# A change to a kernel

A Trainium2 kernel in Tile for eight cores. Each change is traced through the code before it is run; then its result is given, and at the end why.

## The inputs

From the reference program:

~~~python
D_MODEL = 1024
BATCH = 1
SEQ = 256
DEPTH = 2
HEAD_DIM = 64
N_ATTN_HEADS = D_MODEL // HEAD_DIM
N_DIFF_HEADS = N_ATTN_HEADS // 4
DIL_GROUPS = ((128, 1), (512, 4), (2048, 16))
HEADS_PER_DIL = (N_ATTN_HEADS - N_DIFF_HEADS) // len(DIL_GROUPS)
N_DIL_HEADS = HEADS_PER_DIL * len(DIL_GROUPS)
DIL_WIDTH = N_DIL_HEADS * HEAD_DIM
DIFF_QK_DIM = HEAD_DIM // 2
DIFF_QK_WIDTH = N_DIFF_HEADS * 2 * DIFF_QK_DIM
DIFF_V_WIDTH = N_DIFF_HEADS * HEAD_DIM
ATTN_IN_WIDTH = 3 * DIL_WIDTH + 2 * DIFF_QK_WIDTH + DIFF_V_WIDTH
ATTN_SPLITS = [DIL_WIDTH, 2 * DIL_WIDTH, 3 * DIL_WIDTH,
               3 * DIL_WIDTH + DIFF_QK_WIDTH, 3 * DIL_WIDTH + 2 * DIFF_QK_WIDTH]
BLOCK = 128
HGRN_HEADS = 8
HGRN_EXPAND = 128
HGRN_FORGET_DIM = HGRN_HEADS * HGRN_EXPAND
HGRN_VDIM = D_MODEL // HGRN_HEADS
HGRN_CHUNK = 64
HGRN_IN_WIDTH = 2 * HGRN_FORGET_DIM + 2 * D_MODEL
D_FF = 2816
N_EXPERTS = 8
TOP_K = 2
D_FF_EXPERT = 3584
N_EVEN = (DEPTH + 1) // 2
N_ODD = DEPTH // 2
def setup_float32(seed: int = 0) -> dict:
    key = jax.random.key(0)
    ks = iter(jax.random.split(key, 40))
    nrm = lambda shape, scale: jax.random.normal(next(ks), shape, F32) * scale
    gain = lambda shape: 1.0 + nrm(shape, 0.02)
    D, E, O = D_MODEL, N_EVEN, N_ODD
    return {
        "x": nrm((BATCH, SEQ, D), 1.0),
        "attn_norm": gain((E, D)),
        "attn_w_in": nrm((E, D, ATTN_IN_WIDTH), D ** -0.5),
        "dil_q_gain": gain((E, HEAD_DIM)),
        "dil_k_gain": gain((E, HEAD_DIM)),
        "diff_q_gain": gain((E, DIFF_QK_DIM)),
        "diff_k_gain": gain((E, DIFF_QK_DIM)),
        "diff_lambda_q1": nrm((E, DIFF_QK_DIM), 0.1),
        "diff_lambda_k1": nrm((E, DIFF_QK_DIM), 0.1),
        "diff_lambda_q2": nrm((E, DIFF_QK_DIM), 0.1),
        "diff_lambda_k2": nrm((E, DIFF_QK_DIM), 0.1),
        "diff_out_gain": gain((E, HEAD_DIM)),
        "attn_w_out": nrm((E, D, D), D ** -0.5),
        "ffn_norm": gain((E, D)),
        "ffn_w_gate": nrm((E, D, D_FF), D ** -0.5),
        "ffn_w_up": nrm((E, D, D_FF), D ** -0.5),
        "ffn_w_down": nrm((E, D_FF, D), D_FF ** -0.5),
        "hgrn_norm": gain((O, D)),
        "hgrn_w_in": nrm((O, D, HGRN_IN_WIDTH), D ** -0.5),
        "hgrn_lb_logits": nrm((DEPTH, HGRN_FORGET_DIM), 0.5),
        "hgrn_out_gain": gain((O, HGRN_VDIM)),
        "hgrn_w_out": nrm((O, D, D), D ** -0.5),
        "moe_norm": gain((O, D)),
        "moe_w_router": nrm((O, D, N_EXPERTS), D ** -0.5),
        "moe_w_gate": nrm((O, N_EXPERTS, D, D_FF_EXPERT), D ** -0.5),
        "moe_w_up": nrm((O, N_EXPERTS, D, D_FF_EXPERT), D ** -0.5),
        "moe_w_down": nrm((O, N_EXPERTS, D_FF_EXPERT, D), D_FF_EXPERT ** -0.5),
    }
def setup_float32(seed=0):
    import zlib
    import numpy as np
    out = dict(_drawn_inputs(seed))
    spreads = {}
    factors = {'dil_q_gain': 3.86,
     'dil_k_gain': 2.762,
     'diff_q_gain': 3.966,
     'diff_k_gain': 3.127,
     'diff_lambda_q1': 2.787,
     'diff_lambda_k1': 8.0,
     'diff_out_gain': 2.781,
     'hgrn_out_gain': 2.766,
     'ffn_norm': 3.067,
     'moe_norm': 3.418}
    for name, (base, spread) in spreads.items():
        noise = np.random.default_rng([zlib.crc32(name.encode()), seed]).standard_normal(out[name].shape)
        drawn = base * np.exp(spread * noise) if base else spread * noise
        out[name] = __import__('jax').numpy.asarray(drawn.astype(out[name].dtype))
    for name, factor in factors.items():
        out[name] = (out[name] * factor).astype(out[name].dtype)
    return out
def setup_inputs():
    return {k: jnp.asarray(v).astype(jnp.bfloat16) for k, v in setup_float32(0).items()}
~~~

## The kernel

This version passes the check below. Parts that the changes do not touch are left out, as marked.

~~~python
import contextlib
import math
import numpy as np
import ml_dtypes
import concourse.bass as bass
from concourse import mybir
from concourse.kernels.custom_comms.mesh import tile_mesh_allgather_device, tile_mesh_alltoall_device
F32 = mybir.dt.float32
F16 = mybir.dt.float16
BF = mybir.dt.bfloat16
I32 = mybir.dt.int32
U16 = mybir.dt.uint16
AF = mybir.ActivationFunctionType
ALU = mybir.AluOpType
AX = mybir.AxisListType
ALL = ("core_a", "core_b", "hbm")
RG = [list(range(8))]
EPS = 1e-6
LAM_INIT = 0.8 - 0.6 * math.exp(-0.3 * 0)
def input_shard_spec():
    return {
        "attn_w_out": (None, None, ALL),
# ... lines 23 to 35 left out
BIG = 1e30
# ... lines 37 to 57 left out
    def __init__(self, base, size):
        self.o, self.end = base, base + size
    def __call__(self, nbytes):
        o = self.o
        self.o += (nbytes + 31) // 32 * 32
        assert self.o <= self.end, (self.o, self.end)
        return o
SZ = {F32: 4, F16: 2, BF: 2, I32: 4}
def kernel(tc, ins, outs):
# ... lines 67 to 73 left out
    TOTAL = P_SZ + X_SZ + E1_SZ + E2_SZ + GU_SZ
    bP = Bump(0, P_SZ)
# ... lines 76 to 79 left out
    with tc.sbuf_pool(name="sb", bufs=1) as pool, nc.allow_low_precision("fp16 activations"), nc.allow_non_contiguous_dma("weights"), contextlib.ExitStack() as es, tc.manual_schedule(engines={mybir.EngineType.PE, mybir.EngineType.Activation, mybir.EngineType.DVE, mybir.EngineType.SP}):
        def T(b, name, shape, dt):
            n = SZ[dt]
            for s in shape[1:]:
                n *= s
            return pool.tile(shape, dt, name=name, offset=b(n))
# ... lines 86 to 105 left out
        ssA = [T(bP, f"ssA{i}", [128, 8, 2], F32) for i in range(2)]
# ... lines 107 to 109 left out
        sst = T(bP, "sst", [128, 2], F32)
# ... lines 111 to 155 left out
        def colload(t, c, ap, p0, n):
            g.dma_start(out=t[p0:p0 + n, c:c + 1], in_=ap.rearrange("o d -> d o"))
# ... lines 158 to 179 left out
        def wload(out_, in_, probe, units=4):
            todo.append((out_, in_, probe, units))
        def pump(upto=None, hold=None):
            while todo and (upto is None or issued[0] < upto):
                out_, in_, probe, units = todo.pop(0)
                nc.sync.dma_start(out=out_, in_=in_)
                probes.append((probe, units))
                issued[0] += 1
                while sum(u for _, u in probes) >= 16:
                    nc.sync.value_load(probes.pop(0)[0])
            if hold is not None:
                nc.sync.value_load(hold.bitcast(I32))
# ... lines 192 to 197 left out
        def kload(t, src, n):
            for h in range(4):
                wload(t[:, 2 * h:2 * h + 2, :], src.rearrange("(k p) f -> p k f", p=128)[:, 2 * h:2 * h + 2, :], t[0:1, 2 * h + 1, n - 2:n].bitcast(I32), 3 if n < 512 else 4)
# ... lines 201 to 213 left out
        def load_gu(b):
            pair = []
            for j, src in enumerate((mg, mu)):
                t = pool.tile([128, 8, 512], BF, name=f"wgu{b}_{j}", offset=GU0 + (2 * b + j) * 8192)
                kload(t, src[:, b * 512:(b + 1) * 512], 512)
                pair.append(t)
            wgu.append(pair)
        wdn = []
        def load_dn(n):
            for i in range(len(wdn), len(wdn) + n):
                off = E20 + i * 2048 if i < 12 else E10 + (i - 12) * 2048 if i < 24 else GU0 + (i - 24) * 2048
                t = pool.tile([128, 4, 256], BF, name=f"wdn{i}", offset=off)
                f0, c0 = i % 7 * 512, i // 7 * 256
                wload(t[:], md[f0:f0 + 512, c0:c0 + 256].rearrange("(k p) d -> p k d", p=128), t[0:1, 3, 254:256].bitcast(I32))
                wdn.append(t)
# ... lines 229 to 237 left out
        epsc = T(bP, "epsc", [128, 1], F32)
        v.memset(epsc[:], EPS)
        psW = es.enter_context(tc.psum_pool(name="psW", bufs=1, reuse_waits="tile"))
        wps = psW.tile([128, 256], F32, name="wps")
        def warm(n):
            for _ in range(n):
                nc.tensor.matmul(wps[:], lhsT=wz[:, 0:128], rhs=wz[:], start=True, stop=True)
        def table(func):
            s.activation(tdum[0:1, 1:2], tdum[0:1, 0:1], func)
# ... lines 247 to 250 left out
        with tc.psum_pool(name="psA", bufs=1, reuse_waits="tile") as ps:
# ... lines 252 to 266 left out
            for i in range(2):
                pt = ps.tile([128, 8, 128], BF, name=f"ptx{i}", tag=f"b{i}")
# ... lines 269 to 287 left out
            pq = ps.tile([128, 256], F32, name="pq", tag="b2")
            pk = [ps.tile([128, n], F32, name=f"pk{i}", tag=("b3", "b0", "b1")[i]) for i, n in enumerate((256, 128, 128))]
            pv = [ps.tile([128, 256], F32, name=f"pv{t}", tag=("b4", "b2")[t]) for t in range(2)]
            def proj(o, t, s0, s1, c0, first, last):
                for z, hx in enumerate((hi, lo)):
                    for k in range(8):
                        nc.tensor.matmul(o[:, c0:c0 + (s1 - s0) * 64], lhsT=hx[:, k, t * 128:(t + 1) * 128], rhs=wqkv[:, k, s0:s1, :], start=first and k + z == 0, stop=last and k + z == 8)
                        if s0 == 0 and z == 0:
                            warm(1)
# ... lines 297 to 327 left out
            def gains():
                v.tensor_copy(gqb[0:64, 1:2], gqb[0:64, 0:1])
                v.tensor_copy(gkb[0:64, 1:2], gkb[0:64, 0:1])
                v.tensor_scalar(gcol[:], gqb[:], 0.125, None, ALU.mult)
                v.tensor_copy(gk32[:], gkb[:])
                v.tensor_scalar(gcol[64:128, 1:2], gqb[64:128, 1:2], 32.0 ** -0.5, None, ALU.mult)
                v.tensor_tensor(gcol[:], gcol[:], gk32[:], ALU.mult)
            def mkbias(i):
                v.tensor_scalar(bias[:, i, :], dist[:], par[:, i:i + 1], None, ALU.mult)
            norm(1, pk[0][:], 0, 5, lambda: v.tensor_scalar(dist[:, 128:256], dist[:, 128:256], par[:, 12:13], None, ALU.add))
            qT = T(bA, "qT", [128, 2, 128], F32)
            kT = T(bA, "kT", [128, 2, 256], F32)
            pqT = ps.tile([128, 2, 128], F32, name="pqT", tag="b5")
# ... lines 341 to 348 left out
            for f in (1, 0):
                s.activation(qT[:, f, :], pqT[:, f, :], AF.Copy, scale=gcol[:, f:f + 1])
            table(AF.Exp)
            vlist = [(t, z, k) for t in range(2) for z in range(2) for k in range(8)]
            def vproj(n):
                for t, z, k in vlist[:n]:
                    nc.tensor.matmul(pv[t][:], lhsT=(hi, lo)[z][:, k, t * 128:(t + 1) * 128], rhs=wqkv[:, k, 8:12, :], start=k + z == 0, stop=k + z == 8)
                del vlist[:n]
# ... lines 357 to 359 left out
            pkT = ps.tile([128, 2, 256], F32, name="pkT", tag="b6")
            def vscale(t):
                v.tensor_scalar(vs[:, t, :], pv[t][:], rsx[:, t:t + 1], None, ALU.mult)
# ... lines 363 to 369 left out
            sA = ps.tile([128, 512], F32, name="sA", tag="b0")
            sB = ps.tile([128, 256], F32, name="sB", tag="b3")
            sD = [ps.tile([128, 256], F32, name=f"sD{i}", tag=("b5", "b1")[i]) for i in range(2)]
# ... lines 373 to 379 left out
            for i in range(2):
                v.tensor_tensor_reduce(lamj[:], lamb[:, 2 * i, :], lamb[:, 2 * i + 1, :], 1.0, 0.0, ALU.mult, ALU.add, lam[:, i:i + 1])
            s.activation(lam[:], lam[:], AF.Exp)
            nlam = T(bA, "nlam", [128, 1], F32)
            g.tensor_tensor(nlam[:], lam[:, 1:2], lam[:, 0:1], ALU.subtract)
            g.tensor_scalar(nlam[:], nlam[:], -LAM_INIT, None, ALU.add)
            g.tensor_scalar(docol[64:128, :], dob[64:128, :], 1.0 - LAM_INIT, None, ALU.mult)
            nc.tensor.matmul(sD[0][:], lhsT=qT[64:96, 1, :], rhs=kT[64:96, 1, :], start=True, stop=True)
# ... lines 388 to 395 left out
            Z = T(bA, "Z", [128, 3], F32)
            for i in range(2):
                o = 768 + 256 * i
                v.tensor_tensor_reduce(sc[:, o:o + 256], sD[i][:], bias[:, 3, :], 1.0, -3e38, ALU.add, ALU.max, mx[:, 1 + i:2 + i])
                v.tensor_scalar(mx[:, 1 + i:2 + i], mx[:, 1 + i:2 + i], -1.0, None, ALU.mult)
                s.activation(Pm[:, o:o + 256], sc[:, o:o + 256], AF.Exp, bias=mx[:, 1 + i:2 + i], accum_out=Z[:, 1 + i:2 + i])
            v.tensor_tensor_reduce(sc[:, 512:768], sB[:], bias[:, 2, :], 1.0, -3e38, ALU.add, ALU.max, mx[:, 3:4])
            v.tensor_tensor_reduce(sc[:, 0:512], sA[:], bias[:, 0:2, :].rearrange("p a b -> p (a b)"), 1.0, -3e38, ALU.add, ALU.max, mx[:, 0:1])
            v.tensor_scalar(mx[:, 0:1], mx[:, 0:1], mx[:, 3:4], -1.0, ALU.max, ALU.mult)
            s.activation(vs[:, 0, :], pv[0][:], AF.Copy, scale=rsx[:, 0:1])
            s.activation(Pm[:, 0:768], sc[:, 0:768], AF.Exp, bias=mx[:, 0:1], accum_out=Z[:, 0:1])
            table(AF.Sqrt)
            v.reciprocal(Z[:, 1:3], Z[:, 1:3])
            v.tensor_tensor(Z[:, 2:3], Z[:, 2:3], nlam[:], ALU.mult)
            Pd = T(bA, "Pd", [128, 256], F16)
            v.tensor_scalar(Pd[:], Pm[:, 768:1024], Z[:, 1:2], None, ALU.mult)
            v.scalar_tensor_tensor(Pd[:], Pm[:, 1024:1280], Z[:, 2:3], Pd[:], ALU.mult, ALU.add)
            dg = T(bA, "dg", [128, 128], F16)
            v.reciprocal(Z[:, 0:1], Z[:, 0:1])
            v.tensor_scalar(dg[:], id16[:], Z[:, 0:1], None, ALU.mult)
            vscale(1)
            pp4 = [ps.tile([128, 2, 128], F32, name=f"ppt{b}", tag=("b5", "b1", "b6", "b0")[b]) for b in range(4)]
            PT = T(Bump(hi_off, 4096), "PT", [128, 8, 128], F16)
            pm = [ps.tile([128, 128], F32, name=f"pm{f}", tag=("b3", "b4")[f]) for f in range(2)]
            pm2 = [None]
            pd = ps.tile([128, 128], F32, name="pd", tag="b2")
# ... lines 422 to 424 left out
            def pvm(b):
                f, g2 = b // 2, b % 2
                if b == 2:
                    pm2[0] = ps.tile([128, 128], F32, name="pm2", tag="b0")
                for t in range(2):
                    nc.tensor.matmul((pm2[0] if b == 2 else pm[f])[g2 * 64:(g2 + 1) * 64, :], lhsT=vs[:, t, b * 64:(b + 1) * 64], rhs=PT[:, 2 * b + t, :], start=t == 0, stop=t == 1)
            def ptm(b):
                for t in range(2):
                    o = (0, 512, 256)[b] + t * 128
                    nc.tensor.matmul(pp4[b][:, t, :], lhsT=Pm[:, o:o + 128], rhs=dg[:], start=True, stop=True)
# ... lines 435 to 437 left out
            ptm(0)
            s.activation(PT[:, 0:2, :], pp4[0][:], AF.Copy)
            ptm(1)
            pvm(3)
            s.activation(sqd[64:128, :], pm[1][64:128, :], AF.Square, scale=0.125)
            v.tensor_copy(PT[:, 2:4, :], pp4[1][:])
            nc.tensor.matmul(pd[64:128, :], lhsT=one16[64:128, :], rhs=sqd[64:128, :], start=True, stop=True)
            s.activation(rd[64:128, :], pd[64:128, :], AF.Sqrt, bias=epsc[64:128, :])
            ptm(2)
            s.activation(PT[:, 4:6, :], pp4[2][:], AF.Copy)
            pvm(0)
            pvm(1)
            v.reciprocal(rd[64:128, :], rd[64:128, :])
            v.scalar_tensor_tensor(mixs[64:128, 1, :], pm[1][64:128, :], docol[64:128, :], rd[64:128, :], ALU.mult, ALU.mult)
            pvm(2)
            s.activation(mixs[:, 0, :], pm[0][:], AF.Copy)
            s.activation(mixs[0:64, 1, :], pm2[0][0:64, :], AF.Copy)
            v.tensor_copy(col[:], colb[:])
            v.tensor_copy(idw[:, 128:136], wrb[:])
        pump(23, mixs[0:1, 1, 0:2])
        tile_mesh_allgather_device(tc, hallA[:], mixs[:].rearrange("p f t -> p (f t)"), "R p f -> S p R f", replica_groups=RG, stream="a")
        def send_h(ph_, gc, h, hall, ss_in, upto):
# ... lines 460 to 462 left out
            pr = psS.tile([128, 2], F32, name="pssr", tag="prs")
            for t in range(2):
                nc.tensor.matmul(pr[:, t:t + 1], lhsT=hsq[:, t * 128:(t + 1) * 128], rhs=onesb[:, 0:1], start=True, stop=True)
            s.activation(sst[:], pr[:], AF.Copy)
            pump(upto, sst[0:1, 0:1])
            with tc.collective(replica_groups=RG, shared_outs=[hall[:], ss_in[:]], sems=2, stream="b") as cc:
                i1 = cc.remote_dma_broadcast_einops(hall[:], hgs[:], remote_sem=cc.sems[1], repeat="R p f -> S p R f")
                i0 = cc.remote_dma_broadcast_einops(ss_in[:], sst[:], remote_sem=cc.sems[0], repeat="R p f -> S p R f")
                cc.wait_inc(cc.sems[0], i0, acquire=[ss_in[:]])
                cc.wait_inc(cc.sems[1], i1, acquire=[hall[:]])
        def rstd_token(ss_in):
            v.tensor_reduce(rtok[:], ss_in[:].rearrange("p r t -> p t r"), AX.X, ALU.add)
            s.activation(rtok[:], rtok[:], AF.Sqrt, bias=epsc[:], scale=1.0 / 1024)
            v.reciprocal(rtok[:], rtok[:])
        def bcast_mm(ps_tile, col_, scr):
            v.tensor_copy(scr[:], col_[:].unsqueeze(2).to_broadcast([128, 2, 128]))
            for t in range(2):
                nc.tensor.matmul(ps_tile[:, t * 128:(t + 1) * 128], lhsT=scr[:, t, :], rhs=id32, start=True, stop=True)
        hsq_off = bP.o
        hsq = T(bP, "hsq", [128, 256], BF)
        g2row = T(Bump(hsq_off, 512), "g2row", [128, 128], F32)
        hg32 = hown[0]
        h3t = T(bP, "h3t", [128, 2, 128], F16)
        idp = T(bP, "idp", [128, 2, 128], F16)
        rstd = T(bP, "rstd", [128, 256], F32)
        rtok = T(bP, "rtok", [128, 2], F32)
        rex = T(bP, "rex", [128, 2, 128], F32)
        mm = T(bP, "mm", [128, 96], F32)
        cnti = T(bP, "cnti", [1, 2], I32)
        cntf = T(bP, "cntf", [1, 2], F32)
        sst_ = contextlib.ExitStack()
        psS = sst_.enter_context(tc.psum_pool(name="psS", bufs=1, reuse_waits="tile"))
        if True:
            with tc.psum_pool(name="psO", bufs=1, reuse_waits="tile") as ps:
                po = ps.tile([128, 256], F32, name="po")
# ... lines 498 to 500 left out
                for n in range(8):
                    h, f = n // 2, n % 2
                    nc.tensor.matmul(po[:], lhsT=wo[:, h, f, :], rhs=mixv[:, 2 * h:2 * h + 2, f, :], start=False, stop=n == 7)
                send_h(po, col[:, 0:1], hown[0], hallB, ssA[0], 26)
            for b in range(4, 7):
                load_gu(b)
            with tc.psum_pool(name="psF", bufs=1, reuse_waits="tile") as ps:
                FT = [(0, 128), (128, 128), (256, 96)]
# ... lines 509 to 512 left out
                warm(12)
                rstd_token(ssA[0])
                table(AF.Silu)
                prs = psS.tile([128, 256], F32, name="prs", tag="prs")
                pgt = []
                for i, (f0, fn) in enumerate(FT):
                    pg = [ps.tile([128, 256], F32, name=f"pg{i}{j}", tag=f"g{2 * (i % 2) + j}") for j in range(2)]
                    for j, w in enumerate((wfg, wfu)):
                        for k in range(8):
                            nc.tensor.matmul(pg[j][0:fn, :], lhsT=w[:, k, f0:f0 + fn], rhs=hallB[:, k, :], start=k == 0, stop=k == 7)
                        if i == 0 and j == 0:
                            bcast_mm(prs, rtok, rex)
                            s.activation(rstd[:], prs[:], AF.Copy)
                    t = gu[i % 2]
                    v.tensor_tensor(t[0][0:fn, :], pg[0][0:fn, :], rstd[0:fn, :], ALU.mult)
                    s.activation(sil[i % 2][0:fn, :], t[0][0:fn, :], AF.Silu)
                    v.tensor_tensor(t[1][0:fn, :], pg[1][0:fn, :], rstd[0:fn, :], ALU.mult)
                    v.tensor_tensor(hid[0:fn, i, :], sil[i % 2][0:fn, :], t[1][0:fn, :], ALU.mult)
                snd = T(bE2, "snd", [128, 8, 256], F16)
                pd2 = [ps.tile([128, 2, 256], F32, name=f"pd2{i}", tag=f"g{i}") for i in (2, 3, 0, 1)]
                def fdown(b, i0, i1):
                    for i in range(i0, i1):
                        for j in range(2):
                            f0, fn = FT[i]
                            d = 2 * b + j
                            nc.tensor.matmul(pd2[b][:, j, :], lhsT=wfd[0:fn, i, d * 128:(d + 1) * 128], rhs=hid[0:fn, i, :], start=i == 0 and j == 0, stop=i == 2 and j == 1)
# ... lines 539 to 542 left out
                fdown(1, 2, 3)
                s.activation(snd[:, 2:4, :], pd2[1][:], AF.Copy)
                fdown(2, 0, 3)
                v.tensor_copy(snd[:, 4:6, :], pd2[2][:])
                fdown(3, 0, 3)
                s.activation(snd[:, 6:8, :], pd2[3][:], AF.Copy)
                table(AF.Sqrt)
                pump(41, snd[0:1, 7, 0:2])
                tile_mesh_alltoall_device(tc, hallA[:], snd[:], replica_groups=RG, stream="a")
                load_dn(12)
                pr2 = ps.tile([128, 256], F32, name="pr2", tag="g0")
                nc.tensor.matmul(pr2[:], lhsT=id32, rhs=hown[0][:], start=True, stop=False)
                warm(14)
                for r in range(8):
                    nc.tensor.matmul(pr2[:], lhsT=id16[:], rhs=hallA[:, r, :], start=False, stop=r == 7)
                send_h(pr2, col[:, 1:2], hown[1], hallB, ssA[1], 44)
            with tc.psum_pool(name="psH", bufs=1, reuse_waits="tile") as ps:
                bH = Bump(E10, E1_SZ)
# ... lines 561 to 569 left out
                pg2 = ps.tile([128, 128], F32, name="pg2", tag="t3")
                warm(3)
                nc.tensor.matmul(pg2[:], lhsT=ones32[:], rhs=rex[:, 0, :], start=True, stop=True)
                v.tensor_copy(g2row[:], pg2[:])
                warm(3)
                rstd_token(ssA[1])
                table(AF.Sigmoid)
                s.activation(lb, lbv[:, 0:1], AF.Sigmoid)
                prs = psS.tile([128, 256], F32, name="prs2", tag="prs")
                pp = {a: ps.tile([128, 256], F32, name=f"pp{a}", tag=f"pp{a}") for a in (1, 0, 3)}
# ... lines 580 to 582 left out
                def proj(a):
                    for k in range(8):
                        nc.tensor.matmul(pp[a][:], lhsT=whi[:, k, a, :], rhs=hallB[:, k, :], start=k == 0, stop=k == 7)
                proj(1)
                bcast_mm(prs, rtok, rex)
                v.tensor_copy(raw[1][:], pp[1][:])
                v.tensor_scalar(olb, lb, -1.0, 1.0, ALU.mult, ALU.add)
                v.tensor_scalar(nolb, lb, -1.0, None, ALU.add)
                v.tensor_tensor(nrm[1][:], raw[1][:], prs[:], ALU.mult)
                v.tensor_copy(rstd[:], prs[:])
                proj(0)
                pvh = ps.tile([128, 2, 128], F32, name="pvh", tag="t1")
# ... lines 595 to 602 left out
                G = T(bH, "G", [128, 4, 2, 32], F32)
                R = T(bH, "R", [128, 4, 2, 32], F32)
                s.activation(sig[1][:], nrm[1][:], AF.Sigmoid)
                s1 = sig[1][:].rearrange("p (a b) -> p a b", a=8)
                s.activation(d1[:, :, 0:1], s1[:, :, 0:1], AF.Identity, scale=olb, bias=lb)
                v.tensor_scalar(d0[:].rearrange("p a b -> p (a b)"), sig[1][:], olb, lb, ALU.mult, ALU.add)
                v.memset(d0[:, :, 0:1], 0.0)
                s.activation(raw[0][:], pp[0][:], AF.Copy)
                g.tensor_tensor(nrm[0][:], raw[0][:], rstd[:], ALU.mult)
                s.activation(kk[:], sig[1][:], AF.Identity, scale=nolb, bias=olb)
                s.activation(sig[0][:], nrm[0][:], AF.Sigmoid)
                v.tensor_tensor_scan(G[:].rearrange("p a b c -> p (a b c)"), d0[:].rearrange("p a b -> p (a b)"), d1[:].rearrange("p a b -> p (a b)"), 0.0, ALU.mult, ALU.add)
                for t in range(2):
                    s.activation(vh[:, t, :], pvh[:, t, :], AF.Copy, scale=rtok[:, t:t + 1])
                g.tensor_tensor(qs[:], nrm[0][:], sig[0][:], ALU.mult)
                k4 = kk[:].rearrange("p (a b c) -> p a b c", a=4, b=2)
                q4 = qs[:].rearrange("p (a b c) -> p a b c", a=4, b=2)
                def bc(t, b):
                    return t[:, :, b, 31:32].to_broadcast([128, 4, 32])
                KT = T(bH, "KT", [128, 4, 2, 32], F32)
                QT = T(bH, "QT", [128, 4, 2, 32], F32)
                QE = T(bH, "QE", [128, 4, 2, 32], F16)
                QV = T(bH, "QV", [128, 3, 64], F16)
                KS = T(bH, "KS", [128, 4, 2, 32], F16)
# ... lines 627 to 631 left out
                v.tensor_tensor(dec2[:, :, 0], G[:, :, 0, 31], G[:, :, 1, 31], ALU.mult)
                v.reciprocal(R[:], G[:])
                v.tensor_tensor(dd[:], dec2[:, 1, 0:1], dec2[:, 2, 0:1], ALU.mult)
                g.tensor_tensor(QT[:], q4, G[:], ALU.mult)
# ... lines 636 to 644 left out
                psc2 = ps.tile([128, 2, 64], F32, name="psc2", tag="t2")
                pks = ps.tile([128, 2, 128], F16, name="pks", tag="t3")
# ... lines 647 to 650 left out
                kst = T(bH, "kst", [128, 2, 128], F16)
                s.activation(kst[:], pks[:], AF.Copy)
                s.activation(sig[3][:], nrm[3][:], AF.Sigmoid)
                table(AF.Sqrt)
                v.copy_predicated(PTm[:], cmask.rearrange("p (a b) -> p a b", a=2).bitcast(U16), psc2[:])
                S16 = T(bH, "S16", [128, 3, 128], F16)
                pka = ps.tile([128, 2, 128], F32, name="pka", tag="t1")
                pkb = ps.tile([128, 128], F32, name="pkb", tag="pp1")
# ... lines 659 to 664 left out
                po2 = [ps.tile([128, 2, 64], F32, name=f"po{i}", tag=("pp0", "t2")[i]) for i in range(2)]
# ... lines 666 to 675 left out
                pso = ps.tile([128, 2], F32, name="pso", tag="t1")
# ... lines 677 to 679 left out
                ro = T(bH, "ro", [128, 2], F32)
                s.activation(ro[:], pso[:], AF.Sqrt, bias=epsc[:], scale=1.0 / 128)
                sg = T(bH, "sg", [128, 256], F32)
                sg4, sig4 = (x_[:].rearrange("p (a b c) -> p a b c", a=2, b=2) for x_ in (sg, sig[3]))
                v.reciprocal(ro[:], ro[:])
                prb = ps.tile([128, 256], F32, name="prb", tag="pp1")
                bcast_mm(prb, ro, rex)
# ... lines 687 to 689 left out
                v.tensor_tensor(os_[:], sg[:], prb[:], ALU.mult)
                pump(62, os_[0:1, 0:2])
                tile_mesh_allgather_device(tc, hallA[:], os_[:], "R p f -> S p R f", replica_groups=RG, stream="a")
                load_dn(12)
                ph = ps.tile([128, 256], F32, name="ph", tag="t1")
                phT = [ps.tile([128, 128], F32, name=f"phT{t}", tag=("t2", "t3")[t]) for t in range(2)]
                pl = ps.tile([128, 2, 8], F32, name="pl", tag="pp0")
                hgT = hgs[:].rearrange("p (t d) -> p t d", t=2)
                plw = T(bP, "plw", [128, 2, 8], F32)
                for t in range(2):
                    nc.tensor.matmul(phT[t][:], lhsT=hown[1][:, t * 128:(t + 1) * 128], rhs=id32, start=True, stop=False)
                nc.tensor.matmul(ph[:], lhsT=id32, rhs=hown[1][:], start=True, stop=False)
                def h2T(t):
                    for r in range(8):
                        nc.tensor.matmul(phT[t][:], lhsT=hallA[:, r, t * 128:(t + 1) * 128], rhs=who[:, r, :], start=False, stop=r == 7)
                warm(10)
                for r in range(8):
                    nc.tensor.matmul(ph[:], lhsT=who[:, r, :], rhs=hallA[:, r, :], start=False, stop=r == 7)
                v.tensor_scalar(hg32[:], ph[:], col[:, 2:3], None, ALU.mult)
                h2T(0)
                for t in range(2):
                    nc.tensor.matmul(pl[:, t, :], lhsT=hg32[:, t * 128:(t + 1) * 128], rhs=idw[:, 128:136], start=True, stop=True)
                h2T(1)
                v.tensor_tensor(hgT[:, 0, :], phT[0][:], g2row[:], ALU.mult)
                s.activation(rex[:, 0, :], phT[0][:], AF.Square, accum_out=sst[:, 0:1])
                v.tensor_copy(plw[:], pl[:])
                v.tensor_tensor(hgT[:, 1, :], phT[1][:], g2row[:], ALU.mult)
                s.activation(rex[:, 1, :], phT[1][:], AF.Square, accum_out=sst[:, 1:2])
                for t in range(2):
                    s.activation(h3t[:, t, :], phT[t][:], AF.Copy)
            bM = Bump(X0, X_SZ)
            hidm = T(bM, "hidm", [128, 28, 256], BF)
            xe = [T(bM, f"xe{k}", [128, 2, 256], BF) for k in range(4)]
            sel_off = bM.o
            sel = T(bM, "sel", [128, 2, 256], BF)
            selg = T(bM, "selg", [128, 2, 256], BF)
            sg2 = T(bM, "sg2", [128, 2, 256], BF)
            hallT = hallB[:].rearrange("p (t r) d2 -> p t r d2", t=2).rearrange("p t r (q d) -> p t (r q) d", q=2)
            hb = hallT.bitcast(BF)
            sst_.close()
            ps = sst_.enter_context(tc.psum_pool(name="psM", bufs=1, reuse_waits="tile"))
            pgs = [ps.tile([128, 2, 256], F32, name=f"pgm{i}") for i in range(4)]
            if True:
                pump(67, sst[0:1, 0:1])
                with tc.collective(replica_groups=RG, shared_outs=[hallT, L9[:], ssA[0][:]], sems=3, stream="b") as cc:
                    i0 = cc.remote_dma_broadcast_einops(L9[:], plw[:].rearrange("p t e -> p (t e)"), remote_sem=cc.sems[0], repeat="R p f -> S p R f")
                    i1 = cc.remote_dma_broadcast_einops(hallT, hgT, remote_sem=cc.sems[1], repeat="R p t d -> S p t R d")
                    i2 = cc.remote_dma_broadcast_einops(ssA[0][:], sst[:], remote_sem=cc.sems[2], repeat="R p f -> S p R f")
                    cc.wait_inc(cc.sems[0], i0, acquire=[L9[:]])
                    cc.wait_inc(cc.sems[2], i2, acquire=[ssA[0][:]])
                    cc.wait_inc(cc.sems[1], i1, acquire=[hallT])
                pump()
                pxr = [ps.tile([128, 2, 256], F32, name=f"pxr{i}", tag=f"r{i}") for i in range(2)]
                for p_ in pgs + pxr:
                    for j in range(2):
                        nc.tensor.matmul(p_[:, j, :], lhsT=wz[:, 0:128], rhs=wz[:], start=True, stop=True)
                lg = mm[:, 0:16].rearrange("p (t e) -> p t e", t=2)
                v.tensor_reduce(mm[:, 0:16], L9[:].rearrange("p r f -> p f r"), AX.X, ALU.add)
                L = mm[:, 20:36].rearrange("p (a b) -> p a b", a=2)
                M8 = mm[:, 36:52].rearrange("p (a b) -> p a b", a=2)
                t16 = mm[:, 52:68].rearrange("p (a b) -> p a b", a=2)
                own, gate, rt, rtr = mm[:, 68:70], mm[:, 70:72], mm[:, 72:74], mm[:, 74:76]
                pos = mm[:, 76:79]
                v.tensor_tensor(t16, lg, par[:, 4:12].unsqueeze(1).to_broadcast([128, 2, 8]), ALU.mult)
                v.tensor_reduce(own, t16, AX.X, ALU.add)
                for t in range(2):
                    v.max(M8[:, t, :], lg[:, t, 0:8])
                v.tensor_tensor(rt, own, M8[:, :, 1], ALU.is_ge)
                rtb = T(bP, "rtb", [128, 2], BF)
                v.tensor_copy(rtb[:], rt)
                ppos = ps.tile([128, 4], F32, name="ppos", tag="tr")
                nc.tensor.matmul(ppos[:, 0:1], lhsT=triU, rhs=rtb[:, 0:1], start=True, stop=True)
                nc.tensor.matmul(ppos[:, 1:2], lhsT=onesb[:], rhs=rtb[:, 0:1], start=True, stop=False)
                nc.tensor.matmul(ppos[:, 1:2], lhsT=triU, rhs=rtb[:, 1:2], start=False, stop=True)
                nc.tensor.matmul(ppos[:, 2:3], lhsT=onesb[:], rhs=rtb[:, 0:1], start=True, stop=False)
                nc.tensor.matmul(ppos[:, 2:3], lhsT=onesb[:], rhs=rtb[:, 1:2], start=False, stop=True)
                v.tensor_copy(pos, ppos[:, 0:3])
                v.tensor_scalar(cnti[:, 0:1], ppos[0:1, 2:3], 1.0, 256.0, ALU.max, ALU.min)
                v.tensor_scalar(cntf[:, 0:1], pos[0:1, 2:3], 128.5, 127.0, ALU.is_gt, ALU.mult)
                v.tensor_scalar(cnti[:, 1:2], cntf[:, 0:1], 1.0, None, ALU.add)
                warm(15)
                for t in range(2):
                    v.tensor_scalar(sel[:, t, :], ctab[:, 128:384], pos[:, t:t + 1], rt[:, t:t + 1], ALU.is_equal, ALU.mult)
                rstd_token(ssA[0])
                table(AF.Silu)
                for t in range(2):
                    v.tensor_scalar(hb[:, t, :, :], hallT[:, t, :, :], rtok[:, t:t + 1], None, ALU.mult)
                nreg = nc.tensor.value_load(cnti[0:1, 0:1], min_val=1, max_val=256)
                sr = nc.tensor.shape_register(0)
                nreg2 = nc.tensor.value_load(cnti[0:1, 1:2], min_val=1, max_val=128)
                sr2 = nc.tensor.shape_register(1)
                nc.tensor.move_shape([sr], [[(1, nreg)]])
                nc.tensor.move_shape([sr2], [[(1, nreg2)]])
                for k2 in range(4):
                    pxe = pxr[k2] if k2 < 2 else pgs[k2]
                    for j in range(2):
                        k = 2 * k2 + j
                        for t in range(2):
                            nc.tensor.matmul(pxe[:, j, :].shape_from_register(sr), lhsT=hb[:, t, k, :], rhs=sel[:, t, :].shape_from_register(sr), start=t == 0, stop=t == 1)
                    if k2 % 2 == 0:
                        v.tensor_copy(xe[k2][:], pxe[:])
                    else:
                        s.activation(xe[k2][:], pxe[:], AF.Copy)
                warm(3)
                v.tensor_tensor(mm[:, 80:82], M8[:, :, 0], M8[:, :, 1], ALU.add)
                v.scalar_tensor_tensor(mm[:, 82:84], own, 2.0, mm[:, 80:82], ALU.mult, ALU.subtract)
                v.tensor_tensor(mm[:, 82:84], mm[:, 82:84], rtok[:], ALU.mult)
                s.activation(gate, mm[:, 82:84], AF.Tanh, scale=0.5)
                v.tensor_scalar(gate, gate, 0.5, 0.5, ALU.mult, ALU.add)
                v.tensor_tensor(gate, gate, rt, ALU.mult)
                for t in range(2):
                    v.tensor_scalar(selg[:, t, :], ctab[:, 128:384], pos[:, t:t + 1], gate[:, t:t + 1], ALU.is_equal, ALU.mult)
        if True:
            NB = 4
            silm = [T(bP, f"silm{i}", [128, 256], BF) for i in range(2)]
            for f in range(28):
                pg = pgs[f % NB]
                b, fo = f // 4, (f % 4) * 128
                order = [(j, k) for j in range(2) for k in range(8)] if f else [(j, 2 * k2 + i) for k2 in range(4) for j in range(2) for i in range(2)]
                for m, (j, k) in enumerate(order):
                    nc.tensor.matmul(pg[:, j, :].shape_from_register(sr), lhsT=wgu[b][j][:, k, fo:fo + 128], rhs=xe[k // 2][:, k % 2, :].shape_from_register(sr), start=m == 0 or (f > 0 and k == 0), stop=m == 15 or (f > 0 and k == 7))
                s.activation(silm[f % 2][:], pg[:, 0, :], AF.Silu)
                v.tensor_tensor(hidm[:, f, :], silm[f % 2][:], pg[:, 1, :], ALU.mult)
                if f == 3:
                    load_dn(4)
                    pump()
                    nc.tensor.matmul(wps[:, 0:8], lhsT=id16[:], rhs=hallA[:, 0, 0:8], start=True, stop=True)
                if f == 4:
                    for i in range(2):
                        v.tensor_scalar(idp[:, i, :], idb, par[:, 10 + i:11 + i], None, ALU.mult)
            pst = ps.tile([128, 2, 256], BF, name="pst", tag="tr")
            for t in range(2):
                for st in range(2):
                    nc.tensor.transpose(pst[:, st, t * 128:(t + 1) * 128], selg[:, t, st * 128:(st + 1) * 128], idb)
            v.tensor_copy(sg2[:], pst[:])
            PARTS = ((0, 1, 2, 3), (4, 5), (6, 7))
            bS = Bump(X0 + 14336, 4096)
            sndm = [T(bS, f"sndm{i}", [128, 8, 2, 16 * len(d_)], F16) for i, d_ in enumerate(PARTS)]
            bY = Bump(sel_off, 2048)
            yT = [T(bY, f"yT{i}", [128, 256], BF) for i in range(2)]
            ys = [T(bY, f"ys{i}", [128, 2, 128], BF) for i in range(2)]
            bR, bF = Bump(hallA_off, 4096), Bump(hallB_off, 4096)
            rcv = [T(bR, f"rcv{i}", [128, 8, 32 * len(d_)], F16) for i, d_ in enumerate(PARTS)]
            fin = [T(bF, f"fin{i}", [128, 2, 8, 16 * len(d_)], BF) for i, d_ in enumerate(PARTS)]
            fo_ = [T(bP, f"fo{i}", [128, 2, 16 * len(d_)], BF) for i, d_ in enumerate(PARTS)]
            def down(d, f0=0, f1=28):
                py = pgs[d % 2][:, 0, :]
                for f in range(f0, f1):
                    nc.tensor.matmul(py.shape_from_register(sr), lhsT=wdn[d // 2 * 7 + f // 4][:, f % 4, d % 2 * 128:d % 2 * 128 + 128], rhs=hidm[:, f, :].shape_from_register(sr), start=f == 0, stop=f == 27)
                if f1 == 28:
                    if d == 7:
                        s.activation(yT[1][:], py, AF.Copy)
                    else:
                        v.tensor_copy(yT[d % 2][:], py)
            ptrs = [ps.tile([128, 2, 128], F32, name=f"ptr{i}", tag=("tr", "r1")[i]) for i in range(2)]
            for p_ in ptrs:
                nc.tensor.matmul(p_[:, 1, :], lhsT=wz[:, 0:128], rhs=wz[:, 0:128], start=True, stop=True)
            def wide(ap, st):
                return ap.shape_from_register(sr2) if st else ap
            def slotmajor(d):
                ptr = ptrs[d % 2]
                for st in range(2):
                    nc.tensor.matmul(wide(ptr[:, st, :], st), lhsT=yT[d % 2][:, st * 128:(st + 1) * 128], rhs=wide(idb, st), start=True, stop=True)
                if d == 7:
                    v.tensor_copy(ys[d % 2][:], ptr[:])
                else:
                    s.activation(ys[d % 2][:], ptr[:], AF.Copy)
            def residual(d):
                for t in range(2):
                    nc.tensor.matmul(pgs[2 + d % 2][:, 0, t * 128:(t + 1) * 128], lhsT=idp[:, d - 6, :], rhs=h3t[:, t, :], start=t == 0, stop=False)
            def scatter(d):
# ... lines 861 to 865 left out
                P_ = [psc3[:, 0, t * 128:(t + 1) * 128] for t in range(2)]
# ... lines 867 to 869 left out
                if d < 6:
                    for t in range(2):
                        v.scalar_tensor_tensor(o[:, :, t, :], h3t[:, t, :].rearrange("p (s j) -> p s j", s=ns), par[:, 4 + d:5 + d], P_[t].rearrange("p (s j) -> p s j", s=ns), ALU.mult, ALU.add)
                else:
                    o_, i_ = o.rearrange("p s t j -> p t s j"), psc3[:, 0, :].rearrange("p (t s j) -> p t s j", t=2, s=ns)
                    if d == 6:
                        v.tensor_copy(o_, i_)
                    else:
                        s.activation(o_, i_, AF.Copy)
            def send(i):
                tile_mesh_alltoall_device(tc, rcv[i][:], sndm[i][:].rearrange("p s t j -> p s (t j)"), replica_groups=RG, stream=f"x{i}")
            def finish(i):
                n = 32 * len(PARTS[i])
                pr3 = ps.tile([128, 128], F32, name="pr3", tag="r0")
                for r in range(8):
                    nc.tensor.matmul(pr3[:, 0:n], lhsT=id16[:], rhs=rcv[i][:, r, :], start=r == 0, stop=r == 7)
                v.tensor_copy(fo_[i][:].rearrange("p t j -> p (t j)"), pr3[:, 0:n])
                tile_mesh_allgather_device(tc, fin[i][:], fo_[i][:], "R p t j -> S p t R j", replica_groups=RG, stream=f"y{i}")
                c0, c1 = PARTS[i][0] * 128, (PARTS[i][-1] + 1) * 128
                nc.sync.dma_start(out=out[0].rearrange("(t p) d -> p t d", p=128)[:, :, c0:c1], in_=fin[i][:].rearrange("p t r j -> p t (r j)"))
# ... lines 890 to 918 left out
~~~

## The check

Each version is built for the chip and then run in the instruction-level simulator with its race detector on. The run must end, and the outputs must be finite and agree with the reference within bounds. A version can fail by a data race, a semaphore race, a deadlock, NaN or inf, wrong values, a read of memory that it has not written, or a refusal by the build. The simulator fills memory that was never written with NaN and refuses most reads of bytes that still belong to an earlier tile. Tile gives a tile its slot at its first write; tiles of one tag take their slots in the order in which the code first writes them, while other ready work may be reordered; a deadlock over slots is found when the kernel is built. The race detector takes semaphore waits and drains, with what follows from them, as order. Queue order serves between TensorE's matmuls and transposes, except in the row-tile case below; on another engine it does not order a compute instruction's write after an earlier compute instruction's read, whatever the distance. It also counts as data races, when nothing orders them, two engines on one PSUM bank and 32-partition quadrant, reads included; two matmuls from different row tiles of one tiling mode into one bank and quadrant; and two Pool instructions in which different Q7 cores both read or both write the same 16 partitions, the cores being counted from each operand's start partition. A wait on an engine's compute instruction covers its earlier compute instructions. Most reads of SBUF or PSUM bytes last written under another tensor's name are refused, padding included.

## Change 1, to the kernel above

~~~diff
--- before.py
+++ after.py
@@ -707,13 +707,13 @@
                     nc.tensor.matmul(ph[:], lhsT=who[:, r, :], rhs=hallA[:, r, :], start=False, stop=r == 7)
                 v.tensor_scalar(hg32[:], ph[:], col[:, 2:3], None, ALU.mult)
                 h2T(0)
+                h2T(1)
                 for t in range(2):
                     nc.tensor.matmul(pl[:, t, :], lhsT=hg32[:, t * 128:(t + 1) * 128], rhs=idw[:, 128:136], start=True, stop=True)
-                h2T(1)
                 v.tensor_tensor(hgT[:, 0, :], phT[0][:], g2row[:], ALU.mult)
                 s.activation(rex[:, 0, :], phT[0][:], AF.Square, accum_out=sst[:, 0:1])
+                v.tensor_tensor(hgT[:, 1, :], phT[1][:], g2row[:], ALU.mult)
                 v.tensor_copy(plw[:], pl[:])
-                v.tensor_tensor(hgT[:, 1, :], phT[1][:], g2row[:], ALU.mult)
                 s.activation(rex[:, 1, :], phT[1][:], AF.Square, accum_out=sst[:, 1:2])
                 for t in range(2):
                     s.activation(h3t[:, t, :], phT[t][:], AF.Copy)
@@ -730,7 +730,7 @@
             ps = sst_.enter_context(tc.psum_pool(name="psM", bufs=1, reuse_waits="tile"))
             pgs = [ps.tile([128, 2, 256], F32, name=f"pgm{i}") for i in range(4)]
             if True:
-                pump(67, sst[0:1, 0:1])
+                pump(67)
                 with tc.collective(replica_groups=RG, shared_outs=[hallT, L9[:], ssA[0][:]], sems=3, stream="b") as cc:
                     i0 = cc.remote_dma_broadcast_einops(L9[:], plw[:].rearrange("p t e -> p (t e)"), remote_sem=cc.sems[0], repeat="R p f -> S p R f")
                     i1 = cc.remote_dma_broadcast_einops(hallT, hgT, remote_sem=cc.sems[1], repeat="R p t d -> S p t R d")
@@ -738,48 +738,53 @@
                     cc.wait_inc(cc.sems[0], i0, acquire=[L9[:]])
                     cc.wait_inc(cc.sems[2], i2, acquire=[ssA[0][:]])
                     cc.wait_inc(cc.sems[1], i1, acquire=[hallT])
-                pump()
                 pxr = [ps.tile([128, 2, 256], F32, name=f"pxr{i}", tag=f"r{i}") for i in range(2)]
                 for p_ in pgs + pxr:
                     for j in range(2):
                         nc.tensor.matmul(p_[:, j, :], lhsT=wz[:, 0:128], rhs=wz[:], start=True, stop=True)
                 lg = mm[:, 0:16].rearrange("p (t e) -> p t e", t=2)
                 v.tensor_reduce(mm[:, 0:16], L9[:].rearrange("p r f -> p f r"), AX.X, ALU.add)
+                pump(0, mm[0:1, 0:1])
+                pump()
                 L = mm[:, 20:36].rearrange("p (a b) -> p a b", a=2)
                 M8 = mm[:, 36:52].rearrange("p (a b) -> p a b", a=2)
                 t16 = mm[:, 52:68].rearrange("p (a b) -> p a b", a=2)
                 own, gate, rt, rtr = mm[:, 68:70], mm[:, 70:72], mm[:, 72:74], mm[:, 74:76]
                 pos = mm[:, 76:79]
                 v.tensor_tensor(t16, lg, par[:, 4:12].unsqueeze(1).to_broadcast([128, 2, 8]), ALU.mult)
+                v.max(M8[:, 0, :], lg[:, 0, 0:8])
                 v.tensor_reduce(own, t16, AX.X, ALU.add)
-                for t in range(2):
-                    v.max(M8[:, t, :], lg[:, t, 0:8])
+                v.max(M8[:, 1, :], lg[:, 1, 0:8])
+                rtb = T(bP, "rtb", [128, 2], BF)
+                v.tensor_tensor(rtb[:], own, M8[:, :, 1], ALU.is_ge)
                 v.tensor_tensor(rt, own, M8[:, :, 1], ALU.is_ge)
-                rtb = T(bP, "rtb", [128, 2], BF)
-                v.tensor_copy(rtb[:], rt)
                 ppos = ps.tile([128, 4], F32, name="ppos", tag="tr")
                 nc.tensor.matmul(ppos[:, 0:1], lhsT=triU, rhs=rtb[:, 0:1], start=True, stop=True)
                 nc.tensor.matmul(ppos[:, 1:2], lhsT=onesb[:], rhs=rtb[:, 0:1], start=True, stop=False)
                 nc.tensor.matmul(ppos[:, 1:2], lhsT=triU, rhs=rtb[:, 1:2], start=False, stop=True)
                 nc.tensor.matmul(ppos[:, 2:3], lhsT=onesb[:], rhs=rtb[:, 0:1], start=True, stop=False)
                 nc.tensor.matmul(ppos[:, 2:3], lhsT=onesb[:], rhs=rtb[:, 1:2], start=False, stop=True)
+                v.tensor_scalar(cnti[:, 0:1], ppos[0:1, 2:3], 1.0, 256.0, ALU.max, ALU.min)
                 v.tensor_copy(pos, ppos[:, 0:3])
-                v.tensor_scalar(cnti[:, 0:1], ppos[0:1, 2:3], 1.0, 256.0, ALU.max, ALU.min)
-                v.tensor_scalar(cntf[:, 0:1], pos[0:1, 2:3], 128.5, 127.0, ALU.is_gt, ALU.mult)
-                v.tensor_scalar(cnti[:, 1:2], cntf[:, 0:1], 1.0, None, ALU.add)
                 warm(15)
+                v.tensor_reduce(rtok[:], ssA[0][:].rearrange("p r t -> p t r"), AX.X, ALU.add)
+                s.activation(rtok[:], rtok[:], AF.Sqrt, bias=epsc[:], scale=1.0 / 1024)
                 for t in range(2):
                     v.tensor_scalar(sel[:, t, :], ctab[:, 128:384], pos[:, t:t + 1], rt[:, t:t + 1], ALU.is_equal, ALU.mult)
-                rstd_token(ssA[0])
+                    if t == 0:
+                        v.reciprocal(rtok[:], rtok[:])
                 table(AF.Silu)
                 for t in range(2):
                     v.tensor_scalar(hb[:, t, :, :], hallT[:, t, :, :], rtok[:, t:t + 1], None, ALU.mult)
+                ve = {}
+                for e in (v, s):
+                    ne = e.value_load(cnti[0:1, 0:1], min_val=1, max_val=256)
+                    ve[e] = [e.shape_register(i) for i in range(2)]
+                    e.move_shape([ve[e][0]], [[(256, 2), (1, ne)]])
+                    e.move_shape([ve[e][1]], [[(1, ne)]])
                 nreg = nc.tensor.value_load(cnti[0:1, 0:1], min_val=1, max_val=256)
                 sr = nc.tensor.shape_register(0)
-                nreg2 = nc.tensor.value_load(cnti[0:1, 1:2], min_val=1, max_val=128)
-                sr2 = nc.tensor.shape_register(1)
                 nc.tensor.move_shape([sr], [[(1, nreg)]])
-                nc.tensor.move_shape([sr2], [[(1, nreg2)]])
                 for k2 in range(4):
                     pxe = pxr[k2] if k2 < 2 else pgs[k2]
                     for j in range(2):
@@ -787,9 +792,9 @@
                         for t in range(2):
                             nc.tensor.matmul(pxe[:, j, :].shape_from_register(sr), lhsT=hb[:, t, k, :], rhs=sel[:, t, :].shape_from_register(sr), start=t == 0, stop=t == 1)
                     if k2 % 2 == 0:
-                        v.tensor_copy(xe[k2][:], pxe[:])
+                        v.tensor_copy(xe[k2][:].shape_from_register(ve[v][0]), pxe[:].shape_from_register(ve[v][0]))
                     else:
-                        s.activation(xe[k2][:], pxe[:], AF.Copy)
+                        s.activation(xe[k2][:].shape_from_register(ve[s][0]), pxe[:].shape_from_register(ve[s][0]), AF.Copy)
                 warm(3)
                 v.tensor_tensor(mm[:, 80:82], M8[:, :, 0], M8[:, :, 1], ALU.add)
                 v.scalar_tensor_tensor(mm[:, 82:84], own, 2.0, mm[:, 80:82], ALU.mult, ALU.subtract)
@@ -808,7 +813,7 @@
                 order = [(j, k) for j in range(2) for k in range(8)] if f else [(j, 2 * k2 + i) for k2 in range(4) for j in range(2) for i in range(2)]
                 for m, (j, k) in enumerate(order):
                     nc.tensor.matmul(pg[:, j, :].shape_from_register(sr), lhsT=wgu[b][j][:, k, fo:fo + 128], rhs=xe[k // 2][:, k % 2, :].shape_from_register(sr), start=m == 0 or (f > 0 and k == 0), stop=m == 15 or (f > 0 and k == 7))
-                s.activation(silm[f % 2][:], pg[:, 0, :], AF.Silu)
+                s.activation(silm[f % 2][:].shape_from_register(ve[s][1]), pg[:, 0, :].shape_from_register(ve[s][1]), AF.Silu)
                 v.tensor_tensor(hidm[:, f, :], silm[f % 2][:], pg[:, 1, :], ALU.mult)
                 if f == 3:
                     load_dn(4)
@@ -817,6 +822,11 @@
                 if f == 4:
                     for i in range(2):
                         v.tensor_scalar(idp[:, i, :], idb, par[:, 10 + i:11 + i], None, ALU.mult)
+            v.tensor_scalar(cntf[:, 0:1], pos[0:1, 2:3], 128.5, 127.0, ALU.is_gt, ALU.mult)
+            v.tensor_scalar(cnti[:, 1:2], cntf[:, 0:1], 1.0, None, ALU.add)
+            nreg2 = nc.tensor.value_load(cnti[0:1, 1:2], min_val=1, max_val=128)
+            sr2 = nc.tensor.shape_register(1)
+            nc.tensor.move_shape([sr2], [[(1, nreg2)]])
             pst = ps.tile([128, 2, 256], BF, name="pst", tag="tr")
             for t in range(2):
                 for st in range(2):
@@ -832,15 +842,17 @@
             rcv = [T(bR, f"rcv{i}", [128, 8, 32 * len(d_)], F16) for i, d_ in enumerate(PARTS)]
             fin = [T(bF, f"fin{i}", [128, 2, 8, 16 * len(d_)], BF) for i, d_ in enumerate(PARTS)]
             fo_ = [T(bP, f"fo{i}", [128, 2, 16 * len(d_)], BF) for i, d_ in enumerate(PARTS)]
+            for i in range(2):
+                v.memset(yT[i][:], 0.0)
             def down(d, f0=0, f1=28):
                 py = pgs[d % 2][:, 0, :]
                 for f in range(f0, f1):
                     nc.tensor.matmul(py.shape_from_register(sr), lhsT=wdn[d // 2 * 7 + f // 4][:, f % 4, d % 2 * 128:d % 2 * 128 + 128], rhs=hidm[:, f, :].shape_from_register(sr), start=f == 0, stop=f == 27)
                 if f1 == 28:
                     if d == 7:
-                        s.activation(yT[1][:], py, AF.Copy)
+                        s.activation(yT[1][:].shape_from_register(ve[s][1]), py.shape_from_register(ve[s][1]), AF.Copy)
                     else:
-                        v.tensor_copy(yT[d % 2][:], py)
+                        v.tensor_copy(yT[d % 2][:].shape_from_register(ve[v][1]), py.shape_from_register(ve[v][1]))
             ptrs = [ps.tile([128, 2, 128], F32, name=f"ptr{i}", tag=("tr", "r1")[i]) for i in range(2)]
             for p_ in ptrs:
                 nc.tensor.matmul(p_[:, 1, :], lhsT=wz[:, 0:128], rhs=wz[:, 0:128], start=True, stop=True)
~~~

### Trace

1. The hunks in order.
 - Tail of psH: `h2T(1)` moves ahead of the two `pl` matmuls, and `hgT[:, 1, :]` moves ahead of `plw`. Banks t2, t3, pp0.
 - `pump(67, sst[0:1, 0:1])` loses its hold. The later `pump()` moves behind the L9 reduce, with `pump(0, mm[0:1, 0:1])` before it.
 - Router: `v.max` order changes, `rtb` is written straight from the compare, `cnti[:, 0:1]` precedes `pos`, the `cntf`/`cnti[:, 1:2]` pair leaves, and `rstd_token` is unrolled with its reciprocal between the two `sel` writes.
 - New `ve`: value loads and two shape registers on v and on s.
 - `xe` evacuations take `[(256, 2), (1, ne)]`.
 - `silm` activation takes `[(1, ne)]`.
 - `cntf`, `cnti[:, 1:2]`, `nreg2`, `sr2` land after the 28-trip loop.
 - `yT` gets a memset of zero, and `down` evacuates only ne columns.

2. Are the psH reads still after their writes? `h2T(t)` uses `phT[t]` in t2 and t3, started by the transposing matmuls before it; `pl` is in pp0. `hg32` is hown[0], written from `ph` before `pl` reads it. `h2T(1)` reads `hallA` and `who` and continues the open group in `phT[1]`, whose start was `lhsT=hown[1][:, t * 128:(t + 1) * 128], rhs=id32, start=True, stop=False`. `phT[0]`, `phT[1]` and `pl` lie in different banks, so no start flag of one clears another's bits. The new order on v adds no cycle: `hgT` 1 needs `h2T(1)`, which PE now reaches sooner, and `plw` needs `pl`, which needs `hg32`.

3. Does dropping the hold leave a load unordered? `pump(upto)` issues `todo` in the same order either way. The hold was only `nc.sync.value_load(hold.bitcast(I32))`, a pacing wait; the loads' slot dependencies belong to their tiles. `pump(0, mm[0:1, 0:1])` skips its loop, since `issued[0]` is over 0, and loads one F32 that `v.tensor_reduce(mm[:, 0:16], ...)` has just written. SP waits for v, v waits for L9, and L9 is filled by the collective, whose inputs `plw`, `hgT` and `sst` come from v and s. None of these printed steps needs a later SP load, so no cycle appears.

4. Router values. `rtb` from `is_ge` is 0 or 1, exact in BF, and is written on v before the ppos matmuls. `own` is written between the two maxes and read after both. `cnti[:, 0:1]` reads one PSUM element of `ppos`, complete after the last `ppos[:, 2:3]` matmul. `rt` still precedes `sel`. `rtok`: reduce on v, Sqrt on s, reciprocal on v after the first `sel`, then `hb`; each is a tracked read-after-write. `table(AF.Silu)` still follows the Sqrt. Values match the old order.

5. Are the new registers loaded from written bytes? `cnti[0:1, 0:1]` is written by v before all three value loads. Element 1 is now written after the loop, and `nreg2` after that, before `sr2` is first used by `slotmajor`. `cntf` reads `pos[0:1, 2:3]`, which is mm column 78; the loop-side writes touch 80 to 83, so it survives. `ppos` and `pst` share tag tr, and ppos's last reader is the `pos` copy, well before `pst`.

6. `xe`, with ne = 64 as an example. The AP writes columns 0..63 of both halves; `pxe` has the same 256-element pitch. Readers are the gate/up matmuls, whose `rhs=xe[k // 2][:, k % 2, :].shape_from_register(sr)` streams the same 64 columns. At f = 0 the order runs k2 = 0..3 and each read stays within the written columns. No full-width reader of `xe` is printed. Nothing is missing there.

7. `silm`. It is made by `silm = [T(bP, f"silm{i}", [128, 256], BF) for i in range(2)]`, two new names with 512 bytes each per partition. The only printed writer is `s.activation(silm[f % 2][:].shape_from_register(ve[s][1]), ...)`. Trip f = 0: silm0 gets columns 0..63. The next line is unchanged: `v.tensor_tensor(hidm[:, f, :], silm[f % 2][:], pg[:, 1, :], ALU.mult)`, which reads all 256 columns of silm0. Who wrote columns 64..255 under the name silm0? Between the tile's creation and this read only PE matmuls and the activation are issued; the diff's memset is for `yT` alone. Before the change the activation covered all 256, with the PSUM tail made finite by the `wz` matmuls over `pgs`. Trip f = 1 does the same with silm1, f = 2 and f = 27 repeat the gap.

8. Could ne be 256, closing the gap? ne is the number of tokens whose own-expert logit reaches the second largest, clamped to 1..256. With 256 tokens, top 2 and 8 experts, the counts sum to about 512 over eight cores, a mean of 64. Every core at 256 would need 2048, so at least some core, in practice every core, has ne below 256.

9. Does the gap reach the output? `hidm` columns past ne are then formed from unwritten silm. `down` reads `hidm[:, f, :].shape_from_register(sr)`, so only ne columns go on, and the final output would be unharmed on values alone. The harm is the read itself: unwritten bytes hold NaN, or, if the P area had an earlier owner, another tensor's data, which is refused. Multiplying NaN by the zero in `pg[:, 1, 64:]` also leaves NaN in `hidm`.

10. `yT`. The memsets write both tiles fully at sel_off, over `sel` (1024 bytes, two 512-byte tiles). `sel`'s last readers are the `pxe` matmuls, long past. `down(0)` writes 64 columns, the rest stay 0; `down(2)` rewrites the same 64. `slotmajor` reads columns 0..127 and 128..255 as lhsT, all written. d = 7 on s uses `ve[s][1]`, the same count. The contrast with step 7 is plain: the same narrowing was covered here and not for `silm`.

11. Operand legality. v and s may read PSUM, the outputs are SBUF BF, and the pitches fit the tiles. The added memsets are 1024 bytes of existing space, so no sum is needed. `scatter` is left out in part, but it lies after the loop.

12. Weighing. No race, wait cycle or wrong routing was found. The fault of step 7 is met on the first trip and on every schedule: a full-width `silm` read after an ne-wide write. The forecast is a refused read of unwritten memory; the rival label is NaN in `hidm`, which is the same event seen one step later.

Verdict before the run: it reads memory that it has not written, or goes out of bounds (chance of passing: 9 in 100).

### Result

The version read memory that it had not written, or went out of bounds.

~~~text
concourse.bass_interp.WorkerFailure: Worker process crashed during simulation: 1 (exit code 1), 2 (exit code 1), 3 (exit code 1), 4 (exit code 1), 5 (exit code 1), 6 (exit code 1), 7 (exit code 1), 8 (exit code 1)
Worker 1 raised RuntimeError: Attempt to read data for sbuf tensor silm0_1589 (id: 181) accessed memory that's partially uninitialized
(The other workers' errors are in this exception's `raised`, and on stderr.)
~~~

## Trying a fix

Step 7 found this fault: the message's `silm0_1589`, partially uninitialized on all eight workers, is its silm0. A repair must supply both tiles' tails once; zeros leave the `silm` activation narrowed and `hidm` fully written. `xe` and `yT` have no such gap.

~~~diff
--- before.py
+++ after.py
@@ -808,4 +808,6 @@
             NB = 4
             silm = [T(bP, f"silm{i}", [128, 256], BF) for i in range(2)]
+            for i in range(2):
+                v.memset(silm[i][:], 0.0)
             for f in range(28):
                 pg = pgs[f % NB]
~~~

Every column of silm0 and silm1 is written under its own name before the first narrow activation, which Tile makes wait for the memset. Zero times the finite tail of `pg[:, 1, :]` is zero. No space is added. The remaining risk is what the early crash hid: the narrowed `yT` writes on v's second register, and `sr2` loaded after the loop. Both look sound, so a pass is likely. Chance of passing: 87 in 100.

The patched version passed the check.

The pass confirms that both `silm` tiles are written before the multiply; the patched version was not run on a chip. The patch removes the refused read and keeps all of the change; it adds two memsets on v. No printed result depends on the zeros that they write, so the patch only quiets the check. "A repair must supply both tiles' tails once" is too strict: narrowing the multiply to `ve[v][1]` is another place, untested. "partially uninitialized on all eight workers" reads too much: all eight crashed, and that text is worker 1's. That the tail of `pg` is finite rests partly on the unprinted fill of `wz`.

## Why change 1 failed

The deciding rule comes from the check: most reads, v's read of `silm` among them, must find every byte written under that tile's own name, even where no result uses the value. Before the change, the full-width activation wrote all 256 columns of each `silm` tile ahead of the multiply.

On a chip the stale columns go into `hidm` columns past ne. The one printed reader, `hidm[:, f, :].shape_from_register(sr)`, streams ne columns, and `yT` past ne comes from its memset. The garbage therefore reaches no printed result: only the checker objects.

The trace in hindsight. Step 7 decided it, and step 10 holds in its contrast with `yT`. Step 10 is loose in "over `sel` (1024 bytes, two 512-byte tiles)": `sel` is [128, 2, 256] BF, 1024 bytes, but it is one tile; the two 512-byte tiles are `yT`. Step 8's mean of 64 was an estimate; the message confirms that ne was below 256 on worker 1 at least. Step 9 rightly found the printed results unharmed and the read itself refused; its "the zero in `pg[:, 1, 64:]`" rests on the unprinted fill of `wz`, but NaN times any value is NaN, so its conclusion holds. Step 5 is incomplete in "the loop-side writes touch 80 to 83": `gate`, which is `mm[:, 70:72]`, is also written between the `pos` copy and the new `cntf` line; column 78 is still untouched, so its conclusion holds. Steps 2 to 6 and 11 concern places that the patched version keeps, and its pass bears out in the simulator that these places are sound; the failing run itself stopped before the code after the loop.

To carry over. When a change narrows a tile's writer to a register-held width, check that every reader of that tile is no wider, or that the further columns it reads were written under the same name beforehand; here `yT` got one and `silm` did not.
